# A change to a kernel

A Trainium2 kernel in raw Bass. Each change is traced through the code before it is run; then its result is given, and at the end why.

## The inputs

From the reference program:

~~~python
D_MODEL = 2048
BATCH = 1
SEQ = 256
DEPTH = 2
PLE_DIM = 256
POOL_EXPAND = 2
E_POOL = POOL_EXPAND * D_MODEL
POOL_WINDOWS = (2, 4, 8, 16)
N_POOL_GROUPS = len(POOL_WINDOWS)
G_POOL = E_POOL // N_POOL_GROUPS
N_HEADS = D_MODEL // 128
Q_RANK = 512
KV_RANK = 512
NOPE_DIM = 128
ROPE_DIM = 64
V_DIM = 128
QK_DIM = NOPE_DIM + ROPE_DIM
E_MLA = N_HEADS * V_DIM
ROPE_THETA = 10000.0
Q_BLOCK = 128
SM_SCALE = QK_DIM ** -0.5
NEG_INF = -1e30
EPS = 1e-6
N_POOL_LAYERS = (DEPTH + 1) // 2
N_MLA_LAYERS = DEPTH // 2
MLA_IN_DIM = Q_RANK + KV_RANK + ROPE_DIM + E_MLA
DEPTH_2 = 1
MEM_LEN = 256
HEAD_DIM = 64
A_WIDTH = 3 * D_MODEL // 8
A_HEADS = A_WIDTH // HEAD_DIM
A_PATTERNS = ((128, 1), (512, 4), (2048, 16))
B_WIDTH = D_MODEL // 4
B_HEADS = B_WIDTH // HEAD_DIM
BLOCK_Q = 128
C_HEADS = 4
C_VW = 3 * D_MODEL // 8
C_DV = C_VW // C_HEADS
C_DK = C_DV // 2
C_KW = C_HEADS * C_DK
C_GATE_RANK = 16
C_GATE_TAU = 16.0
C_CHUNK = 64
MIX_WIDTH = A_WIDTH + B_WIDTH + C_VW
def setup_inputs(seed=0):
    out = dict(first_inputs(seed))
    for name, value in second_inputs(seed + 1).items():
        if name != "x":
            out[name + "_2"] = value
    return out
def setup_inputs(seed=0):
    import zlib
    import numpy as np
    out = dict(_drawn_inputs(seed))
    spreads = {}
    factors = {'pool_scale': 2.949,
     'mla_q_norm': 4.87,
     'mla_kv_norm': 3.716,
     'ple_norm': 8.0,
     'mem_norm_2': 8.0,
     'f_bias_2': 64.0,
     'c_gate_b_2': 7.554,
     'c_norm_2': 5.779,
     'norm_cross_2': 8.0,
     'conv_b_2': 38.233,
     'norm_ffn_2': 8.0}
    for name, (base, spread) in spreads.items():
        noise = np.random.default_rng([zlib.crc32(name.encode()), seed]).standard_normal(out[name].shape)
        drawn = base * np.exp(spread * noise) if base else spread * noise
        out[name] = __import__('jax').numpy.asarray(drawn.astype(out[name].dtype))
    for name, factor in factors.items():
        out[name] = (out[name] * factor).astype(out[name].dtype)
    return out
~~~

## The kernel

This version passes the check below. Parts that the changes do not touch are left out, as marked.

~~~python
import math
from collections import defaultdict, namedtuple
from contextlib import ExitStack, contextmanager
import numpy as np
import concourse.bass as bass
from concourse import mybir
F32, F32R, I32 = mybir.dt.float32, mybir.dt.float32r, mybir.dt.int32
ACT = mybir.ActivationFunctionType
ALU = mybir.AluOpType
AXX = mybir.AxisListType.X
D = 2048
T = 256
KT = D // 128
NCH = D // 512
EPS = 1e-6
# ... lines 16 to 19 left out
NOPE, ROPE, VD = 128, 64, 128
A_W, B_W, C_KW, C_VW = 768, 512, 384, 768
A_H, B_H, C_H, C_DK, C_DV = 12, 8, 4, 96, 192
# ... lines 23 to 31 left out
D_FF = 5504
FKT = D_FF // 128
# ... lines 34 to 40 left out
RAW, RING, LEAD = 8, 4, 3
# ... lines 42 to 51 left out
GAIN_TILES = {"pre0": 16, "pre1": 16, "ple0": 16, "ple1": 16, "pool_scale": 32, "q_norm": 4, "kv_norm": 4, "mix": 16,
              "cross": 16, "ffn": 16, "mem": 16, "conv_b": 43, "conv_w0": 43, "conv_w1": 43, "conv_w2": 43}
GAIN = {name: sum(list(GAIN_TILES.values())[:k]) for k, name in enumerate(GAIN_TILES)}
# ... lines 55 to 65 left out
def shape_constants():
    s, t = np.arange(128)[:, None], np.arange(256)[None, :]
    ident = np.eye(128, dtype=np.float32)
# ... lines 69 to 101 left out
class Tally:
    def __init__(self):
        self.n, self.reg, self.per = defaultdict(int), None, {}
    def at(self, name, k=0):
        v = self.n.get(name, 0) + k
        return self.reg * self.per[name] + v if self.reg is not None and self.per.get(name) else v
    def add(self, name, k=1):
        self.n[name] = self.n.get(name, 0) + k
    @contextmanager
    def loop(self, reg, turns, **per):
        begin = dict(self.n)
        self.reg, self.per = reg, per
        yield
        got = {k: v - begin.get(k, 0) for k, v in self.n.items() if v != begin.get(k, 0)}
        assert got == {k: v for k, v in per.items() if v}, f"loop counts {got}, said {per}"
        for k, v in got.items():
            self.n[k] = begin.get(k, 0) + turns * v
        self.reg, self.per = None, {}
def units_of(nkt, width=512):
    if nkt == FKT:
        return [(2 * u, 2 * u + 1) for u in range(19)] + [(k,) for k in range(38, 43)]
    per = 1024 // width if width < 256 else 2
    return [tuple(range(k, min(k + per, nkt))) for k in range(0, nkt, per)]
def build(nc, a, out):
# ... lines 126 to 128 left out
    def S(name):
        if name not in sems:
            sems[name] = ctx.enter_context(nc.semaphore(name))
        return sems[name]
    base = (nc.sbuf_base + 63) // 64 * 64
    limit = nc.sbuf_usable_end
    def at(name, off, shape, dt=F32):
        size = int(np.prod(shape[1:])) * 4
        assert base + off + size <= limit, (name, base + off + size - limit)
        return nc.alloc_sbuf_tensor_at(name, shape, dt, offset=base + off)[:]
# ... lines 139 to 144 left out
    w_hi = fixed("w_hi", [128, RING, 1024], F32R)
    w_lo = fixed("w_lo", [128, RING, 1024], F32R)
    h = fixed("h", [128, 2, D])
    ident = fixed("identity", [128, 128])
    gain = fixed("gain_columns", [128, 512])[:, 0:GAIN_COLS]
    causal = fixed("causal_mask", [128, 256])
    junk = fixed("junk", [128, 512])
    sums = fixed("square_sums", [128, 16, 2, 4])
    ms = fixed("mean_square", [128, 16, 2])
    rt = fixed("root", [128, 16, 2])
    rstd = fixed("rstd", [128, 16, 2])
# ... lines 156 to 158 left out
    def arena(name, off, shape, dt=F32):
        return at(name, A0 + off, shape, dt)
    xhl = arena("x_hi_lo", 0, [128, KT, 2, T], F32R)
    xh, xl = xhl[:, :, 0, :], xhl[:, :, 1, :]
# ... lines 163 to 176 left out
    part = arena("lo_part", 118784, [128, 4, T])
# ... lines 178 to 213 left out
    LG_ = [arena(f"logits{j}", 7680 * j + 5632, [128, 512]) for j in range(4)]
# ... lines 215 to 251 left out
    ge = [arena(f"gla_decay{n}", o, [96, C_H, T]) for n, o in enumerate((8192, 26624))]
    gqs = [arena(f"gla_q_decayed{n}", o, [96, C_H, T]) for n, o in enumerate((12288, 32768))]
    gks = [arena(f"gla_k_decayed{n}", o, [96, C_H, T]) for n, o in enumerate((16384, 36864))]
    gat = arena("gla_attn", 20480, [128, 3, C_H, 128])
    oc = arena("gla_out", 40960, [128, 2, C_H, C_DV])
    osq = arena("gla_squares", 32768, [128, 2, C_H, C_DV])
    cst = arena("gla_stats", 47104, [128, 3, 8])
# ... lines 259 to 267 stand in the diff
    fout = arena("final_out", 8192, [128, 2, D])
    ps = ctx.enter_context(nc.psum_tensor("ps", [128, 8, 512], F32))[:]
    def MM(s, tt):
        return ps[:, 2 * s + tt, :]
    def TB(b):
        return ps[:, 4 + b, :]
    def hi_half(n):
        return ps[:, 4 * n:4 * n + 4, 0:T]
    def lo_half(n):
        return ps[:, 4 * n:4 * n + 4, T:2 * T]
# ... lines 278 to 297 left out
    def products(eng, linear, more=0):
        eng.wait_ge(S("w_used"), UNITS_END[linear] + RING + more)
    def evacuated(eng, linear):
        for back in (2, 1):
            c = CHUNKS_END[linear] - back
            eng.wait_ge(S(f"mm_free{c % 2}"), c // 2 + 2)
    def gate_columns_out(eng):
        for n in (CHUNKS_END["ckv"], CHUNKS_END["ckv"] + 1):
            eng.wait_ge(S(f"mm_free{n % 2}"), n // 2 + 2)
    def chunk_out(eng, linear, c, of=4):
        n = CHUNKS_END[linear] - of + c
        eng.wait_ge(S(f"mm_free{n % 2}"), n // 2 + 2)
    def banks_read(eng, t):
        for b in range(4):
            eng.wait_ge(S(f"t_free{b}"), (t.n["bank"] - b + 3) // 4 + 1)
# ... lines 313 to 317 left out
    MLA = Attention("mla", HEADS, NOPE, VD, 128)
# ... lines 319 to 322 left out
        before = None
        for part in parts:
# ... lines 325 to 339 left out
    def _(sp):
        t = Tally()
        def unit(src, kts, width):
# ... lines 343 to 347 left out
            dst = raw[:, slot, 0:n].rearrange("p (k n) -> p k n", n=width)
            sp.dma_start(dst, src).then_inc(S(f"raw_full{slot}"), 16)
            t.add("unit")
        def chunk(w, nkt, col, width=512):
            for kts in units_of(nkt, width):
                unit(w[:, kts[0]:kts[-1] + 1, bass.ds(col, width)], kts, width)
# ... lines 354 to 366 left out
        for n, kts in enumerate(units_of(KT)):
# ... lines 368 to 377 left out
        with sp.Fori(0, 2) as g, t.loop(g, 2, unit=32):
            for c in range(2):
                chunk(w_pout, 32, g * 1024 + c * 512)
        def columns(w, col=0):
# ... lines 382 to 393 left out
        with sp.Fori(0, 2) as g, t.loop(g, 2, unit=8):
# ... lines 395 to 400 left out
        for col, width in Z_FIRST:
            chunk(w_in2, KT, col, width)
        with sp.Fori(0, 2) as g, t.loop(g, 2, unit=16):
            for c in range(2):
                chunk(w_in2, KT, g * 2 * ZW + (c + 4) * ZW, ZW)
        for col, width in Z_LAST:
# ... lines 407 to 423 left out
        with sp.Fori(0, 10) as g, t.loop(g, 10, unit=16):
# ... lines 425 to 431 left out
        for n in range(4):
            tt, cols = n // 2, slice(n % 2 * 1024, n % 2 * 1024 + 1024)
# ... lines 434 to 437 left out
    def _(pe):
        t = Tally()
        pe.sem_inc(S("w_used"), RING)
# ... lines 441 to 446 left out
        def to_bank(src, f0, tiles=2):
            b = take_bank()
            for k in range(tiles):
                for tt in range(2):
                    f = f0 + k * 128
                    last = pe.transpose(TB(b)[:, k * 256 + tt * 128:k * 256 + tt * 128 + 128], src[:, tt, f:f + 128], ident)
            last.then_inc(S("t_full"), 1)
        def xpose(src, nkt, ready=None):
# ... lines 455 to 458 left out
        def last_banks(n):
            total = t.n["bank"]
            def ready(k):
                if k % 2 == 0:
                    g = total - n + k // 2
                    pe.wait_ge(S(f"t_free{g % 4}"), g // 4 + 2)
            return ready
        def chunk(xhi, xlo, nkt, width=512, ready=None):
            s = t.n.get("chunk", 0) % 2
            pe.wait_ge(S(f"mm_free{s}"), t.at(f"set{s}", 1))
            units = units_of(nkt, width)
            for kts in units:
                slot = t.n.get("unit", 0) % RING
                pe.wait_ge(S("w_lo"), t.at("unit", RAW + 1))
                for n, k in enumerate(kts):
                    if ready:
                        ready(k)
                    wh = w_hi[:, slot, n * width:(n + 1) * width]
                    wl = w_lo[:, slot, n * width:(n + 1) * width]
                    for tt in range(2):
                        tok = slice(tt * 128, tt * 128 + 128)
                        dst = MM(s, tt)[:, 0:width]
                        pe.matmul(dst, xhi[:, k, tok], wh, start=k == 0, stop=False)
                        pe.matmul(dst, xhi[:, k, tok], wl, start=False, stop=False)
                        last = pe.matmul(dst, xlo[:, k, tok], wh, start=False, stop=k == nkt - 1)
                last.then_inc(S("w_used"), 1)
                t.add("unit")
            t.add("chunk")
            t.add(f"set{s}")
            return s
        def feature_chunk(xs, nkt, banks, width=512, ready=None):
            s = t.n.get("chunk", 0) % 2
            pe.wait_ge(S(f"mm_free{s}"), t.at(f"set{s}", 1))
            for kts in units_of(nkt, width):
                slot = t.n.get("unit", 0) % RING
                pe.wait_ge(S("w_lo"), t.at("unit", RAW + 1))
                for n, k in enumerate(kts):
                    if ready:
                        ready(k)
                    for j in range(width // 128):
                        cols = slice(n * width + j * 128, n * width + j * 128 + 128)
                        bank = ps[:, 4 * banks + j, :]
                        pe.matmul(bank, w_hi[:, slot, cols], xs[:, k].rearrange("p s n -> p (s n)"),
                                  start=k == 0, stop=False, skip_group_check=True)
                        last = pe.matmul(bank[:, 0:T], w_lo[:, slot, cols], xs[:, k, 0, :],
                                         start=False, stop=k == nkt - 1, skip_group_check=True)
                last.then_inc(S("w_used"), 1)
                t.add("unit")
# ... lines 507 to 513 stand in the diff
                    source_ready(g)
                to_bank(src, g * 256)
            def ready(k):
                if k % 2 == 0:
                    if k // 2 + 3 < KT // 2:
                        turn(k // 2 + 3)
                    n = first + k // 2
                    pe.wait_ge(S(f"t_free{n % 4}"), n // 4 + 2)
            for g in range(3):
# ... lines 523 to 529 stand in the diff
                chunk(xh, xl, KT)
        def columns(xhi=xh, xlo=xl, nkt=KT, turns=2, ready=None, width=512):
            with pe.Fori(0, turns) as g, t.loop(g, turns, unit=2 * len(units_of(nkt)), chunk=2, set0=1, set1=1):
                for c in range(2):
                    chunk(xhi, xlo, nkt, width, ready if c == 0 else None)
        def split_ready(name, before=0):
            return lambda k: pe.wait_ge(S(name), before + k // 2 + 1) if k % 2 == 0 else None
        ready = split_ready("x_split")
# ... lines 538 to 562 left out
        for c in (-2, -1):
            n = CHUNKS_END["pool"] + c
            pe.wait_ge(S(f"mm_free{n % 2}"), n // 2 + 2)
        pe.wait_ge(S("ident_in"), 16)
        ready_ple = split_ready("p_split")
        columns(yh, yl, 32, ready=lambda k: pe.wait_ge(S("y_lo"), Y_PIECES.index(k) + 1) if k in Y_PIECES else None)
# ... lines 569 to 578 left out
        for tt in range(2):
            last = pe.transpose(TB(b)[0:64, tt * 128:tt * 128 + 128], kpe[:, tt, :], ident)
        last.then_inc(S("t_full"), 1)
# ... lines 582 to 590 left out
        with pe.Fori(0, 2) as g, t.loop(g, 2, unit=8, chunk=4, set0=2, set1=2):
# ... lines 592 to 600 left out
        def attention(parts, chunks):
            def scores(j, head):
# ... lines 603 to 612 left out
                for q, (c0, nk) in enumerate(((0, at.keys0), (at.keys0, 256))):
                    dst, tok = ps[:, s, c0:c0 + nk], slice(q * 128, q * 128 + 128)
# ... lines 615 to 669 left out
        chunk(xh, xl, KT, ready=split_ready("mem_split"))
# ... lines 671 to 685 left out
        for tt in range(2):
# ... lines 687 to 690 left out
        for tt in range(2):
# ... lines 692 to 697 left out
        pe.matmul(TB(b)[0:B_H, 128:256], lf8[:, 1, :], trio[:, 0:128], start=False, stop=True).then_inc(S("t_full"), 1)
        chunk(xh, xl, KT, ZW)
        columns(turns=2, width=ZW)
        for _, width in Z_LAST:
            chunk(xh, xl, KT, width)
        attention([DILATED, FORGETTING], "z")
        for hd in range(C_H):
# ... lines 705 to 709 left out
            last.then_inc(S("t_full"), 1)
# ... lines 711 to 722 left out
        for tt in range(2):
# ... lines 724 to 727 left out
            last.then_inc(S("t_full"), 1)
        for lv in range(8):
# ... lines 730 to 732 left out
            for tt in range(2 if lv else 1):
# ... lines 734 to 738 left out
                last.then_inc(S("t_full"), 1)
# ... lines 740 to 747 left out
        linear(mix, lambda g: pe.wait_ge(S("mix_ready"), 1) if g == (A_W + B_W) // 256 else None,
               lambda: pe.wait_ge(S("gla_out_read"), 1))
        first_chunk(h, lambda g: chunk_out(pe, "out2", g // 2))
        evacuated(pe, "cq")
        attention([CROSS], "cq")
        xpose(cot, 4)
# ... lines 754 to 783 stand in the diff
            chunk(fyh, fyl, FKT, ready=None if c else y_ready)
        assert t.n["unit"] == TOTAL_UNITS and t.n["chunk"] == CHUNKS_END["down"], t.n
    @block.scalar
    def _(act):
        t = Tally()
        def hi(k):
            for _ in range(k):
                u = t.n.get("unit", 0)
                if t.reg is not None or u < TOTAL_UNITS:
                    slot = u % RAW
                    full = 16 * (u // RAW + 1)
                    act.wait_ge(S(f"raw_full{slot}"), t.reg * (t.per["unit"] * 16 // RAW) + full if t.reg is not None else full)
                    act.wait_ge(S("w_used"), t.at("unit", 1))
                    act.activation(w_hi[:, u % RING, :], raw[:, slot, :], ACT.Copy).then_inc(S("w_hi"), 1)
                t.add("unit")
        def chunk(units):
            hi(units)
            s = t.n.get("chunk", 0) % 2
            t.add("chunk")
            act.wait_ge(S("w_used"), t.at("unit", RING - LEAD))
            return s
        def skip(units):
            hi(units)
            t.add("chunk")
        def xpose_hi(dst, nkt, g0=None):
            for g in range(nkt // 2):
                act.wait_ge(S("t_full"), t.at("bank", 1))
# ... lines 811 to 813 left out
                else:
                    for k in range(2):
                        last = act.activation(dst[:, 2 * g + k, :], bank[:, k * 256:k * 256 + 256], ACT.Copy,
                                              scale=gain[:, g0 + 2 * g + k:g0 + 2 * g + k + 1])
                last.then_inc(S("x_hi"), 1)
                t.add("bank")
        def square(src, dst, scale=1.0, width=512):
            if t.n.get("junk"):
                act.wait_ge(S("junk_written"), t.at("junk"))
            act.activation(junk[:, 0:width], src, ACT.Square, scale=scale, accum_out=dst).then_inc(S("junk_written"), 1)
            t.add("junk")
        def first_chunk(g0=None, src=None, slot=None, between=None, features=None):
            for g in range(KT // 2):
                if features is None:
                    xpose_hi(xh[:, 2 * g:2 * g + 2, :], 2, None if g0 is None else g0 + 2 * g)
                else:
                    split_hi(xh, features, g, g0)
                hi(1)
                if between:
                    between(g)
                if src is not None:
                    c, tt = g // 2, g % 2
                    square(src[:, tt, c * 512:(c + 1) * 512], sums[:, slot, tt, c:c + 1])
            if src is not None:
                act.wait_ge(S("junk_written"), t.at("junk"))
                act.sem_inc(S(f"sums{slot}"), 1)
                root(slot)
            s = t.n["chunk"] % 2
# ... lines 842 to 852 stand in the diff
            last.then_inc(S(f"mm_free{s}"), 1)
        def from_bank(dst, src, *more):
            b = t.n["bank"] % 4
            act.wait_ge(S("t_full"), t.at("bank", 1))
            last = act.activation(dst, TB(b)[src], ACT.Copy)
            if more:
                last = act.activation(more[0], TB(b)[src], ACT.Copy, scale=more[1])
            last.then_inc(S(f"t_free{b}"), 1)
# ... lines 861 to 864 left out
            last.then_inc(S("x_hi"), 1)
        act.dma_start(gain, a["gain_columns"]).then_inc(S("gains_in"), 16)
        act.wait_ge(S("gains_in"), 16)
        for g in range(KT // 2):
            if 2 * g in X_PIECES:
                act.wait_ge(S(f"x_in{X_PIECES.index(2 * g)}"), 16)
# ... lines 871 to 883 stand in the diff
        def gate_silu(g, c):
            act.wait_ge(S("gate_in"), 2 * g + c + 1)
            act.activation(sg[:, 4 * c:4 * c + 4, :], gin, ACT.Silu).then_inc(S("gate_silu"), 1)
        def y_hi(n):
            k = slice(Y_PIECES[n], Y_PIECES[n + 1])
            act.activation(yh[:, k, :], y32[:, k, :], ACT.Copy).then_inc(S("y_hi"), 1)
        for g in range(WB):
# ... lines 891 to 893 left out
            if g == 0:
                hi(6)
                act.wait_ge(S("x_mean_square"), 1)
                act.activation(rrow, rrow, ACT.Sqrt).then_inc(S("x_root"), 1)
# ... lines 898 to 919 left out
        act.wait_ge(S("w_used"), RING + UNITS_END["pool"] - 8)
# ... lines 921 to 949 left out
        def split_p(n):
            act.wait_ge(S(f"ple_in{n}"), 16)
            act.activation(ph, pfeat, ACT.Copy).then_inc(S("x_hi"), 1)
# ... lines 953 to 964 left out
        for tt in range(2):
            last = latent(s, tt, 0, MIN_W, 0, 4, 0)
        last.then_inc(S(f"mm_free{s}"), 1)
        s = chunk(8)
        more = Q_RANK - MIN_W
        for tt in range(2):
            latent(s, tt, 0, more, MIN_W, 4, 1)
            last = latent(s, tt, more, MIN_W, Q_RANK, 5, 0)
        last.then_inc(S(f"mm_free{s}"), 1)
        s = chunk(8)
        more = Q_RANK + KV_RANK - 2 * MIN_W
        for tt in range(2):
# ... lines 977 to 979 left out
        last.then_inc(S(f"mm_free{s}"), 1)
        for c in range(4):
            if c == 1:
                root(4)
                root(5)
            if c == 2:
                hi(2)
                from_bank(kpt[0:64], (slice(0, 64), slice(0, 256)))
# ... lines 988 to 995 stand in the diff
                xpose_hi(klh, 4, GAIN["kv_norm"])
        with act.Fori(0, 2) as g, t.loop(g, 2, unit=8, chunk=4):
            for c in range(4):
                read_out(chunk(2), lambda tt: kv[:, tt, bass.ds(g * 2048 + c * 512, 512)], scale=5)
        def attention(parts):
            def step(j, head):
# ... lines 1002 to 1006 left out
                if head(0):
# ... lines 1008 to 1011 left out
                    act.activation(QK[s][0:at.d], TB(s)[0:at.d, :].rearrange("p (m n) -> p m n", m=2), ACT.Copy).then_inc(S("at_TE"), 1)
# ... lines 1013 to 1048 left out
        act.activation(la, la, ACT.Exp, scale=-1.0).then_inc(S("gate_exp"), 1)
# ... lines 1050 to 1054 left out
        with act.Fori(0, 2) as g, t.loop(g, 2, unit=16, chunk=2):
            for c in range(2):
                z_out(chunk(8), g * 2 * ZW + (c + 4) * ZW, ZW)
        for col, width in Z_LAST:
# ... lines 1059 to 1061 left out
        for hd in range(C_H):
            act.wait_ge(S("t_full"), t.at("bank", 1))
            b = t.n["bank"] % 4
            act.activation(gq[:, hd, :], TB(b)[0:C_DK, 0:256], ACT.Copy, scale=C_DK ** -0.5)
            act.activation(gk[:, hd, :], TB(b)[0:C_DK, 256:512], ACT.Copy).then_inc(S(f"t_free{b}"), 1)
# ... lines 1067 to 1074 left out
        for tt in range(2):
# ... lines 1076 to 1078 left out
        def gla_norm(g):
# ... lines 1080 to 1083 left out
            if g == 1:
                act.wait_ge(S("gla_ms"), 1)
                act.activation(cst[:, 1, :], cst[:, 0, :], ACT.Sqrt).then_inc(S("gla_root"), 1)
        act.wait_ge(S("gla_o"), 1)
        first_chunk(between=gla_norm)
        for c in range(1, NCH):
            skip(8)
        products(act, "out2")
        read_out(first_chunk(GAIN["cross"], h, 10), lambda tt: cqt[:, tt, :], scale=10)
        attention([CROSS])
        heads_done(act, "end")
        xpose_hi(xh, 4)
# ... lines 1096 to 1114 stand in the diff
                square(h[:, tt, c * 512:(c + 1) * 512], sums[:, 12, tt, c:c + 1])
        def y_hi(n):
            k = slice(8 * n, min(8 * n + 8, FKT))
            act.wait_ge(S("y_pairs"), 2 * n + 2 if n < 4 else 11)
            act.activation(fyh[:, k, :], fy[:, k, :], ACT.Copy).then_inc(S("fy_hi"), 1)
# ... lines 1120 to 1137 stand in the diff
        act.wait_ge(S("junk_written"), t.at("junk"))
        act.sem_inc(S("sums12"), 1)
        root(12)
    @block.vector
    def _(dve):
        t = Tally()
        dve.sem_inc(S("w_lo"), RAW)
# ... lines 1145 to 1150 stand in the diff
            ins.then_inc(S("dve_chain"), 1)
            t.add("chain")
            dve.wait_ge(S("dve_chain"), t.at("chain"))
        def lo(k):
            for _ in range(k):
                u = t.n.get("unit", 0)
                if t.reg is not None or u < TOTAL_UNITS:
                    dve.wait_ge(S("w_hi"), t.at("unit", 1))
                    dve.tensor_tensor(w_lo[:, u % RING, :], raw[:, u % RAW, :], w_hi[:, u % RING, :].bitcast(F32), ALU.subtract)\
                       .then_inc(S("w_lo"), 1)
                t.add("unit")
        def chunk(units):
            lo(units)
            s = t.n.get("chunk", 0) % 2
            t.add("chunk")
            dve.wait_ge(S("w_used"), t.at("unit", RING - LEAD))
            return s
        def skip(units):
            lo(units)
            t.add("chunk")
        def xpose_lo(dst, hi_part, nkt, g0=None):
            for g in range(nkt // 2):
                dve.wait_ge(S("x_hi"), t.at("xh", 1))
# ... lines 1174 to 1183 left out
                last.then_inc(S(f"t_free{b}"), 1)
                t.add("bank")
                t.add("xh")
        def first_chunk(g0=None, slot=None, between=None, features=None, sem=None):
            for g in range(KT // 2):
                k = slice(2 * g, 2 * g + 2)
                if features is None:
                    xpose_lo(xl[:, k, :], xh[:, k, :], 2, None if g0 is None else g0 + 2 * g)
                else:
                    split_lo(xl, xh, features, g, g0, sem)
                lo(1)
                if between:
                    between(g)
            if slot is not None:
                norm(slot)
            s = t.n["chunk"] % 2
            t.add("chunk")
# ... lines 1201 to 1211 stand in the diff
            inverse(slot)
        def split_lo(dst, hi_part, src, g, g0, sem):
            dve.wait_ge(S("x_hi"), t.at("xh", 1))
            for k in range(2 * g, 2 * g + 2):
                last = dve.scalar_tensor_tensor(dst[:, k, :], src[:, k, :], gain[:, g0 + k:g0 + k + 1], hi_part[:, k, :].bitcast(F32),
                                                ALU.mult, ALU.subtract)
            last.then_inc(S(sem), 1)
            t.add("xh")
        def step(ins):
            ins.then_inc(S("dve_chain"), 1)
            t.add("chain")
        def stepped():
            dve.wait_ge(S("dve_chain"), t.at("chain"))
# ... lines 1225 to 1234 left out
        for tt in range(2):
# ... lines 1236 to 1242 left out
        link(dve.scalar_tensor_tensor(ang, turns_, -(2 * math.pi - 6.28125), ang, ALU.mult, ALU.add))
        link(dve.tensor_scalar(red, ang, math.pi / 2, math.pi, ALU.add, ALU.is_gt))
        link(dve.tensor_scalar(red, red, -2 * math.pi, math.pi / 2, ALU.mult, ALU.add))
        link(dve.tensor_tensor(red, red, ang, ALU.add))
        dve.tensor_scalar(red, red, PI, -PI, ALU.min, ALU.max).then_inc(S("rope_reduced"), 1)
        dve.tensor_scalar(ang, ang, PI, -PI, ALU.min, ALU.max).then_inc(S("rope_reduced"), 1)
# ... lines 1249 to 1258 stand in the diff
            w = WINDOWS[g]
            sw = wsum[g % 2]
            step(dve.tensor_tensor(sw[:, :, PAD:PAD + w - 1], sw[:, :, PAD:PAD + w - 1],
                                   edge[:, g, 0:w - 1].unsqueeze(1).broadcast_to([128, 4, w - 1]), ALU.mult))
            stepped()
            dve.scalar_tensor_tensor(sw[:, :, PAD:], sw[:, :, PAD:], 1.0 / w, uw[:, :, PAD:], ALU.mult, ALU.subtract).then_inc(S("pooled"), 1)
        def pooled_lo(g, c):
# ... lines 1266 to 1270 left out
            dve.sem_inc(S("pooled_lo"), 1)
# ... lines 1272 to 1287 left out
        def y_out(g, c):
            for j in range(4):
                f = 4 * c + j
                n = GAIN["pool_scale"] + 8 * g + f
                last = dve.scalar_tensor_tensor(y32[:, 8 * g + f, :], mixd[:, j, :], gain[:, n:n + 1], sg[:, f, :], ALU.mult, ALU.mult)
            last.then_inc(S("y_done"), 1)
            dve.wait_ge(S("y_done"), 2 * g + c + 1)
        def y_lo(n):
            k = slice(Y_PIECES[n], Y_PIECES[n + 1])
            dve.wait_ge(S("y_hi"), n + 1)
            dve.tensor_tensor(yl[:, k, :], y32[:, k, :], yh[:, k, :].bitcast(F32), ALU.subtract).then_inc(S("y_lo"), 1)
# ... lines 1299 to 1301 left out
        for g in range(WB):
# ... lines 1303 to 1307 left out
            if g == 0:
                lo(5)
                dve.wait_ge(S("x_sum_row"), 1)
                dve.tensor_scalar(rrow, ps[:, 0, 0:T], 1.0 / D, EPS, ALU.mult, ALU.add).then_inc(S("x_mean_square"), 1)
                dve.wait_ge(S("x_mean_square"), 1)
                dve.sem_inc(S("x_sum_read"), 1)
# ... lines 1314 to 1365 left out
        def layer_end(n, slot, mixer):
# ... lines 1367 to 1369 left out
            def update(c):
                cols = slice(c * 512, c * 512 + 512)
# ... lines 1372 to 1449 left out
        for tt in range(2):
# ... lines 1451 to 1457 left out
        def attention(parts):
            def logits(j, head):
                s, (at, hd) = slot(j, 1), head(1)
                dve.wait_ge(S("at_S"), t.at("at", j))
                scale = (NOPE + ROPE if at is MLA else at.d) ** -0.5
                for q, (c0, nk) in enumerate(((0, at.keys0), (at.keys0, 256))):
                    src, dst = ps[:, s, c0:c0 + nk], LG_[s][:, c0:c0 + nk]
# ... lines 1465 to 1473 left out
            def output(j, head):
# ... lines 1475 to 1477 left out
                for q in range(2):
                    src, scale = ps[:, s, q * at.dv:q * at.dv + at.dv], prc[:, s, q:q + 1]
# ... lines 1480 to 1482 left out
                    else:
                        dst, col = {"a": (mix, 0), "b": (mix, A_W), "cross": (cot, 0)}[at.name]
# ... lines 1485 to 1517 left out
        for tt in range(2):
# ... lines 1519 to 1544 left out
        def attn_part(tt, lv, first=False):
            dve.wait_ge(S("t_full"), t.at("bank", 1))
            b = t.n["bank"] % 4
            src = TB(b).rearrange("p (h n) -> p h n", h=C_H)
            if first:
                ins = dve.tensor_tensor(gat[:, tt], src, gmask[:, 0, :].unsqueeze(1).broadcast_to([128, C_H, 128]), ALU.mult)
            elif lv == 0:
                ins = dve.tensor_copy(gat[:, 2], src)
            else:
                ins = dve.copy_predicated(gat[:, tt], gmask[:, lv, :].bitcast(I32).unsqueeze(1).broadcast_to([128, C_H, 128]), src)
            ins.then_inc(S(f"t_free{b}"), 1)
            t.add("bank")
        for tt in range(2):
            attn_part(tt, 0, True)
        banks_read(dve, t)
        def decayed(lv):
            dve.wait_ge(S("gla_e"), lv + 1)
            dve.tensor_tensor(gqs[lv % 2], gq, ge[lv % 2], ALU.mult)
            dve.tensor_tensor(gks[lv % 2], gk, ge[lv % 2], ALU.mult).then_inc(S("gla_s"), 1)
# ... lines 1564 to 1571 left out
        for tt in range(2):
            last = dve.tensor_copy(oc[:, tt], ps[:, 0:4, tt * C_DV:(tt + 1) * C_DV])
        link(last)
        dve.sem_inc(S("gla_out_read"), 1)
        def gla_norm(g):
            if g == 0:
# ... lines 1578 to 1581 left out
                dve.tensor_scalar(cst[:, 0, :], cst[:, 0, :], 1.0 / C_DV, EPS, ALU.mult, ALU.add).then_inc(S("gla_ms"), 1)
# ... lines 1583 to 1592 left out
        def add_chunk(s, col):
            for tt in range(2):
                hc = h[:, tt, bass.ds(col, 512)]
                last = dve.tensor_tensor(hc, hc, MM(s, tt), ALU.add)
            last.then_inc(S(f"mm_free{s}"), 1)
        s = first_chunk(between=gla_norm)
        dve.wait_ge(S("w_used"), t.at("unit", RING - LEAD))
        add_chunk(s, 0)
        for c in range(1, NCH):
            add_chunk(chunk(8), c * 512)
        first_chunk(GAIN["cross"], 10)
        attention([CROSS])
        xpose_lo(xl, xh, 4)
# ... lines 1606 to 1670 stand in the diff
        dve.wait_ge(S("final_gained"), NCH)
        for tt in range(2):
            for c in range(2):
                cols = slice(c * 1024, c * 1024 + 1024)
                dve.tensor_scalar(fout[:, tt, cols], fout[:, tt, cols], rstd[:, 12, tt:tt + 1], None, ALU.mult).then_inc(S("final"), 1)
    @block.gpsimd
    def _(pool):
        t = Tally()
# ... lines 1679 to 1682 left out
        def stage(part, first=None):
            def rows_of(s, hd):
                row = hd + 4 if isinstance(hd, int) and hd < 4 else hd - 4
                pool.tensor_copy(QK[s][64:66, 0, :], cq2[:, bass.ds(hd, 1), :].rearrange("p o n -> p (o n)"))
                pool.tensor_copy(QK[s][64:66, 1, :], ck2[:, bass.ds(row, 1), :].rearrange("p o n -> p (o n)")).then_inc(S("rows_staged"), 1)
# ... lines 1688 to 1711 left out
        def load(dst, src, sem):
            pool.dma_start(dst, src).then_inc(S(sem), 16)
        def layer_end(n):
# ... lines 1715 to 1717 left out
            for c in range(NCH):
                chunk_out(pool, ("pool_out", "mla_out")[n], c)
                cols = slice(c * 512, c * 512 + 512)
# ... lines 1721 to 1740 left out
        for tt in range(2):
# ... lines 1742 to 1776 left out
        for tt in range(2):
# ... lines 1778 to 1782 left out
        for c in range(NCH):
            chunk_out(pool, "down", c)
            cols = slice(c * 512, c * 512 + 512)
# ... lines 1786 to 1807 left out
~~~

## The check

Each version is built for the chip and then run in the instruction-level simulator with its race detector on. The run must end, and the outputs must be finite and agree with the reference within bounds. A version can fail by a data race, a semaphore race, a deadlock, NaN or inf, wrong values, a read of memory that it has not written, or a refusal by the build. The simulator fills memory that was never written with NaN and refuses most reads of bytes that still belong to an earlier tile. The race detector takes semaphore waits and drains, with what follows from them, as order. Queue order serves between TensorE's matmuls and transposes, except in the row-tile case below; on another engine it does not order a compute instruction's write after an earlier compute instruction's read, whatever the distance. It also counts as data races, when nothing orders them, two engines on one PSUM bank and 32-partition quadrant, reads included; two matmuls from different row tiles of one tiling mode into one bank and quadrant; and two Pool instructions in which different Q7 cores both read or both write the same 16 partitions, the cores being counted from each operand's start partition. A wait on an engine's compute instruction covers its earlier compute instructions. Most reads of SBUF or PSUM bytes last written under another tensor's name are refused, padding included.

## Change 1, to the kernel above

~~~diff
--- before.py
+++ after.py
@@ -259,9 +259,11 @@
     cqt = arena("cross_q", 32768, [128, 2, 512])
     cot = arena("cross_out", 36864, [128, 2, 512])
     fy = arena("ffn_y", 32768, [128, FKT, T])
-    fgs = arena("ffn_gate", 109568, [128, 2, 512])
-    fvs = arena("ffn_val", 113664, [128, 2, 512])
+    fpart = arena("ffn_lo_part", 109568, [128, 4, T])
+    fgr = arena("ffn_gate", 113664, [128, 4, T])
     fcv = arena("ffn_conv", 117760, [128, 4, T])
+    frow = arena("ffn_rstd_row", 121856, [128, T])
+    diag, fones = junk[:, 0:256].rearrange("p (t n) -> p t n", n=128), junk[:, 256:384]
     fyl = arena("ffn_y_lo", 32768, [128, FKT, T], F32R)
     fyh = arena("ffn_y_hi", 76800, [128, FKT, T], F32R)
     fgain = arena("final_gain", 0, [128, D])
@@ -507,7 +509,28 @@
             t.add("chunk")
             t.add(f"set{s}")
             return s
-        def first_chunk(src, source_ready=None, width=512, banks_ready=None):
+        def feature_pairs(xhi, xlo, nkt, width=512, ready=None):
+            s = t.n.get("chunk", 0) % 2
+            pe.wait_ge(S(f"mm_free{s}"), t.at(f"set{s}", 1))
+            for kts in units_of(nkt, width):
+                slot = t.n.get("unit", 0) % RING
+                pe.wait_ge(S("w_lo"), t.at("unit", RAW + 1))
+                for n, k in enumerate(kts):
+                    if ready:
+                        ready(k)
+                    for j in range(width // 128):
+                        cols = slice(n * width + j * 128, n * width + j * 128 + 128)
+                        wh, wl = w_hi[:, slot, cols], w_lo[:, slot, cols]
+                        dst = MM(s, j // 2)[:, (j % 2) * T:(j % 2) * T + T]
+                        pe.matmul(dst, wh, xhi[:, k, :], start=k == 0 and j % 2 == 0, stop=False, skip_group_check=True)
+                        pe.matmul(dst, wh, xlo[:, k, :], start=False, stop=False, skip_group_check=True)
+                        last = pe.matmul(dst, wl, xhi[:, k, :], start=False, stop=k == nkt - 1, skip_group_check=True)
+                last.then_inc(S("w_used"), 1)
+                t.add("unit")
+            t.add("chunk")
+            t.add(f"set{s}")
+            return s
+        def first_chunk(src, source_ready=None, width=512, banks_ready=None, run=chunk):
             first = t.n["bank"]
             def turn(g):
                 if source_ready:
@@ -523,7 +546,7 @@
                 turn(g)
             if banks_ready:
                 banks_ready()
-            chunk(xh, xl, KT, width, ready)
+            run(xh, xl, KT, width, ready)
         def linear(src, source_ready=None, banks_ready=None):
             first_chunk(src, source_ready, banks_ready=banks_ready)
             for _ in range(3):
@@ -754,30 +777,23 @@
         ready = last_banks(2)
         for c in range(NCH):
             chunk(xh, xl, 4, ready=ready if c == 0 else None)
-        first_chunk(h, lambda g: chunk_out(pe, "co", g // 2))
-        def to_features(src, width, s, v):
-            pe.wait_ge(S(f"mm_free{s}"), v)
-            for k2 in range(2):
-                to_bank(src, k2 * 256, min(2, width // 128 - 2 * k2))
-        def gate_out(width):
-            s = t.n["chunk"] % 2
-            to_features(fgs, width, s, t.at(f"set{s}", 1))
-        def up_turn(width, next_width):
-            chunk(xh, xl, KT, width)
-            gate_out(width)
-            chunk(xh, xl, KT, next_width)
-            s = t.n["chunk"] % 2
-            to_features(fvs, width, s, t.at(f"set{s}", 1))
-        with pe.Fori(0, 9) as g, t.loop(g, 9, unit=16, chunk=2, set0=1, set1=1, bank=4, bank0=1, bank1=1, bank2=1, bank3=1):
-            up_turn(512, 512)
-        up_turn(512, 384)
-        chunk(xh, xl, KT, 384)
-        gate_out(384)
-        s = (t.n["chunk"] - 1) % 2
-        value_out = s, t.at(f"set{s}", 1)
+        first_chunk(h, lambda g: chunk_out(pe, "co", g // 2), run=feature_pairs)
+        banks_read(pe, t)
+        def rstd_row(k):
+            if k == 8:
+                pe.wait_ge(S("ffn_diag"), 1)
+                chunk_out(pe, "co", 3)
+                for tt in range(2):
+                    last = pe.matmul(ps[:, 0, tt * 128:tt * 128 + 128], fones, diag[:, tt, :], start=True, stop=True)
+                last.then_inc(S("ffn_row"), 1)
+        feature_chunk(xhl, KT, 1, ready=rstd_row)
+        pe.wait_ge(S("ffn_row_read"), 1)
+        with pe.Fori(0, 9) as g, t.loop(g, 9, unit=16, chunk=2, set0=1, set1=1):
+            feature_chunk(xhl, KT, 0)
+            feature_chunk(xhl, KT, 1)
+        feature_chunk(xhl, KT, 0, 384)
+        feature_chunk(xhl, KT, 1, 384)
         def y_ready(k):
-            if k == 8:
-                to_features(fvs, 384, *value_out)
             if k % 8 == 0:
                 pe.wait_ge(S("fy_lo"), k // 8 + 1)
         for c in range(NCH):
@@ -842,11 +858,11 @@
             t.add("chunk")
             act.wait_ge(S("w_used"), t.at("unit", RING - LEAD))
             if src is not None:
-                act.wait_ge(S(f"rstd{slot}"), 1)
+                act.wait_ge(S("rstd"), slot)
             return s
         def root(slot):
-            act.wait_ge(S(f"mean_square{slot}"), 1)
-            act.activation(rt[:, slot, :], ms[:, slot, :], ACT.Sqrt).then_inc(S(f"root{slot}"), 1)
+            act.wait_ge(S("mean_square"), slot)
+            act.activation(rt[:, slot, :], ms[:, slot, :], ACT.Sqrt).then_inc(S("root"), 1)
         def read_out(s, dst, func=ACT.Copy, scale=None, width=512):
             for tt in range(2):
                 last = act.activation(dst(tt), MM(s, tt)[:, 0:width], func, scale=1.0 if scale is None else rstd[:, scale, tt:tt + 1])
@@ -871,13 +887,12 @@
             split_hi(xh, xt, g, GAIN["pre0"])
             hi(1)
         hi(LEAD)
-        def lo_part_out(banks):
-            n = t.n.get("chunk", 0)
+        def lo_part_out(banks, dst=part, nt=4):
             t.add("chunk")
             act.wait_ge(S("w_used"), t.at("unit", RING - LEAD))
-            if n:
-                act.wait_ge(S(f"mm_free{(n - 1) % 2}"), (n - 1) // 2 + 2)
-            act.activation(part, lo_half(banks), ACT.Copy).then_inc(S("lo_part"), 1)
+            act.wait_ge(S("part_free"), t.at("part", 1))
+            act.activation(dst, lo_half(banks)[:, 0:nt, :], ACT.Copy).then_inc(S("lo_part"), 1)
+            t.add("part")
         def pooled_hi(g, c):
             act.wait_ge(S("pooled"), 2 * g + c + 1)
             act.activation(phl[:, 4 * c:4 * c + 4, 0, :], wsum[g % 2][:, :, PAD:], ACT.Copy).then_inc(S("pooled_hi"), 1)
@@ -988,8 +1003,8 @@
                 xpose_hi(qlh, 4, GAIN["q_norm"])
             col = c * MIN_W + MIN_W - more - ROPE
             read_out(chunk(6 if c == 2 else 8), lambda tt: gm[:, tt, col:col + MIN_W], ACT.Silu, scale=3, width=MIN_W)
-        act.wait_ge(S("rstd4"), 1)
-        act.wait_ge(S("rstd5"), 1)
+        act.wait_ge(S("rstd"), 4)
+        act.wait_ge(S("rstd"), 5)
         for c in range(6):
             read_out(chunk(2), lambda tt: qt[:, tt, c * 512:(c + 1) * 512], scale=4)
             if c == 0:
@@ -1096,19 +1111,18 @@
         for c in range(NCH):
             skip(2)
         products(act, "co")
-        read_out(first_chunk(GAIN["ffn"], h, 11), lambda tt: fgs[:, tt, :], scale=11)
-        def silu_conv(width):
+        read_out(first_chunk(GAIN["ffn"], h, 11), lambda tt: fgr[:, 2 * tt:2 * tt + 2, :].rearrange("p k n -> p (k n)"))
+        def silu_conv(nt):
             act.wait_ge(S("conv_done"), t.at("conv", 1))
-            act.activation(fcv[:, 0:width // 128, :], fcv[:, 0:width // 128, :], ACT.Silu).then_inc(S("conv_silu"), 1)
+            act.activation(fcv[:, 0:nt, :], fcv[:, 0:nt, :], ACT.Silu).then_inc(S("conv_silu"), 1)
             t.add("conv")
-            t.add("bank", 4)
-        def up_turn(width, next_width, units=8):
-            skip(units)
-            hi(4)
-            silu_conv(width)
-            read_out(chunk(4), lambda tt: fgs[:, tt, 0:next_width], scale=11, width=next_width)
-        with act.Fori(0, 9) as g, t.loop(g, 9, unit=16, chunk=2, conv=1, bank=4):
-            up_turn(512, 512)
+        with act.Fori(0, 9) as g, t.loop(g, 9, unit=16, chunk=2, conv=1, part=2):
+            hi(5)
+            silu_conv(4)
+            hi(3)
+            lo_part_out(1, fpart)
+            hi(8)
+            lo_part_out(0, fpart)
         def square_out(c):
             chunk_out(act, "down", c)
             for tt in range(2):
@@ -1120,18 +1134,23 @@
         for n in range(2):
             y_hi(n)
             hi(2)
-        up_turn(512, 384, 4)
+        hi(1)
+        silu_conv(4)
+        hi(3)
+        lo_part_out(1, fpart)
         for n in range(2, 4):
             y_hi(n)
             hi(2)
         hi(4)
-        t.add("chunk")
+        lo_part_out(0, fpart[:, 0:3, :], 3)
+        hi(5)
+        silu_conv(3)
         hi(3)
-        silu_conv(384)
+        lo_part_out(1, fpart[:, 0:3, :], 3)
         for n in range(4, 6):
             y_hi(n)
         for c in range(NCH):
-            skip(len(units_of(FKT)) - (0 if c else 3))
+            skip(len(units_of(FKT)))
             if c:
                 square_out(c - 1)
         square_out(NCH - 1)
@@ -1145,6 +1164,7 @@
         for name in ("mm_free0", "mm_free1", "t_free0", "t_free1", "t_free2", "t_free3"):
             dve.sem_inc(S(name), 1)
         dve.sem_inc(S("gated"), 2)
+        dve.sem_inc(S("part_free"), 1)
         dve.sem_inc(S("at_done"), 4)
         dve.sem_inc(S("at_PTE"), 4)
         def link(ins):
@@ -1201,11 +1221,11 @@
             return s
         def mean(slot, width, cols=NCH):
             link(dve.reduce_sum(ms[:, slot, :], sums[:, slot, :, 0:cols], AXX))
-            dve.tensor_scalar(ms[:, slot, :], ms[:, slot, :], 1.0 / width, EPS, ALU.mult, ALU.add).then_inc(S(f"mean_square{slot}"), 1)
+            dve.tensor_scalar(ms[:, slot, :], ms[:, slot, :], 1.0 / width, EPS, ALU.mult, ALU.add).then_inc(S("mean_square"), 1)
         def inverse(slot):
-            dve.wait_ge(S(f"root{slot}"), 1)
-            dve.reciprocal(rstd[:, slot, :], rt[:, slot, :]).then_inc(S(f"rstd{slot}"), 1)
-            dve.wait_ge(S(f"rstd{slot}"), 1)
+            dve.wait_ge(S("root"), slot)
+            dve.reciprocal(rstd[:, slot, :], rt[:, slot, :]).then_inc(S("rstd"), 1)
+            dve.wait_ge(S("rstd"), slot)
         def norm(slot, width=D):
             dve.wait_ge(S(f"sums{slot}"), 1)
             mean(slot, width)
@@ -1249,10 +1269,12 @@
         def chunk_sum(dst, banks):
             n = t.n.get("chunk", 0)
             t.add("chunk")
-            dve.wait_ge(S("lo_part"), n + 1)
+            dve.wait_ge(S("lo_part"), t.at("part", 1))
             step(dve.tensor_tensor(dst, hi_half(banks), part, ALU.add))
             stepped()
             dve.sem_inc(S(f"mm_free{n % 2}"), 1)
+            dve.sem_inc(S("part_free"), 1)
+            t.add("part")
         def by_rstd(x):
             return dve.tensor_tensor(x, x, rrow.unsqueeze(1).broadcast_to([128, 4, T]), ALU.mult)
         def mean_of_window(g):
@@ -1606,65 +1628,106 @@
         for c in range(NCH):
             add_chunk(chunk(2), c * 512)
         first_chunk(GAIN["ffn"], 11)
-        def up_turn(width, tile, then, units=8):
-            nt = width // 128
-            s = chunk(units)
-            for tt in range(2):
-                last = dve.tensor_scalar(fvs[:, tt, 0:width], MM(s, tt)[:, 0:width], rstd[:, 11, tt:tt + 1], None, ALU.mult)
-            last.then_inc(S(f"mm_free{s}"), 1)
-            lo(min(then, 1))
-            b0 = t.n["bank"] % 4
-            bank = lambda k: TB((b0 + k // 2) % 4)[:, (k % 2) * 256:(k % 2) * 256 + 256]
+        dve.memset(fones, 1.0)
+        for tt in range(2):
+            last = dve.tensor_scalar(diag[:, tt, :], ident, rstd[:, 11, tt:tt + 1], None, ALU.mult)
+        link(last)
+        dve.sem_inc(S("ffn_diag"), 1)
+        lo(2)
+        dve.wait_ge(S("ffn_row"), 1)
+        link(dve.tensor_copy(frow, ps[:, 0, 0:T]))
+        dve.sem_inc(S("ffn_row_read"), 1)
+        gate_columns = t.n["chunk"] - 1
+        dve.wait_ge(S(f"mm_free{gate_columns % 2}"), gate_columns // 2 + 2)
+        def by_frow(x, nt):
+            link(dve.tensor_tensor(x[:, 0:nt, :], x[:, 0:nt, :], frow.unsqueeze(1).broadcast_to([128, nt, T]), ALU.mult))
+        def conv(nt, tile):
             col = lambda name, k: gain[:, bass.ds(tile + (GAIN[name] + k), 1)]
-            dve.wait_ge(S("t_full"), t.at("bank", 2))
+            by_frow(fgr, nt)
+            lo(1)
             for k in range(nt):
-                last = dve.tensor_scalar(fcv[:, k, :], bank(k), col("conv_w2", k), col("conv_b", k), ALU.mult, ALU.add)
+                last = dve.tensor_scalar(fcv[:, k, :], fgr[:, k, :], col("conv_w2", k), col("conv_b", k), ALU.mult, ALU.add)
             link(last)
-            lo(min(then, 1))
+            lo(1)
             for k in range(nt):
-                last = dve.scalar_tensor_tensor(fcv[:, k, 1:T], bank(k)[:, 0:T - 1], col("conv_w1", k), fcv[:, k, 1:T], ALU.mult, ALU.add)
+                last = dve.scalar_tensor_tensor(fcv[:, k, 1:T], fgr[:, k, 0:T - 1], col("conv_w1", k), fcv[:, k, 1:T], ALU.mult, ALU.add)
             link(last)
-            lo(min(then, 1))
+            lo(1)
             for k in range(nt):
-                last = dve.scalar_tensor_tensor(fcv[:, k, 2:T], bank(k)[:, 0:T - 2], col("conv_w0", k), fcv[:, k, 2:T], ALU.mult, ALU.add)
-                if k == 1:
-                    last.then_inc(S(f"t_free{b0}"), 1)
+                last = dve.scalar_tensor_tensor(fcv[:, k, 2:T], fgr[:, k, 0:T - 2], col("conv_w0", k), fcv[:, k, 2:T], ALU.mult, ALU.add)
             link(last)
-            dve.sem_inc(S(f"t_free{(b0 + 1) % 4}"), 1)
             dve.sem_inc(S("conv_done"), 1)
-            t.add("bank", 2)
+        def silu_by_rstd(nt):
+            dve.wait_ge(S("conv_silu"), t.at("conv", 1))
             t.add("conv")
-            if then > 3:
-                skip(then - 3)
-            dve.wait_ge(S("t_full"), t.at("bank", 2))
-            dve.wait_ge(S("conv_silu"), t.at("conv"))
-            for k2 in range(2):
-                n = min(2, nt - 2 * k2)
-                b = t.n["bank"] % 4
-                ins = dve.tensor_tensor(fy[:, bass.ds(tile + 2 * k2, n), :], fcv[:, 2 * k2:2 * k2 + n, :],
-                                        TB(b)[:, 0:n * 256].rearrange("p (k n) -> p k n", n=256), ALU.mult)
-                ins.then_inc(S("y_pairs") if k2 else S(f"t_free{b}"), 1)
-                t.add("bank")
-            dve.wait_ge(S("y_pairs"), t.at("pair", 1))
-            dve.sem_inc(S(f"t_free{b}"), 1)
+            by_frow(fcv, nt)
+        def up_sum(dst, banks, nt):
+            s = (t.n["chunk"]) % 2
+            t.add("chunk")
+            dve.wait_ge(S("lo_part"), t.at("part", 1))
+            t.add("part")
+            link(dve.tensor_tensor(dst[:, 0:nt, :], hi_half(banks)[:, 0:nt, :], fpart[:, 0:nt, :], ALU.add))
+            dve.sem_inc(S(f"mm_free{s}"), 1)
+        def gate_sum(nt):
+            up_sum(fgr, 0, nt)
+            dve.sem_inc(S("part_free"), 1)
+        def y_out(nt, tile):
+            dve.tensor_tensor(fy[:, bass.ds(tile, nt), :], fcv[:, 0:nt, :], fpart[:, 0:nt, :], ALU.mult).then_inc(S("y_pairs"), 1)
             t.add("pair")
-        with dve.Fori(0, 9) as g, t.loop(g, 9, unit=16, chunk=2, chain=3, bank=4, conv=1, pair=1):
-            up_turn(512, g * 4, 8)
+            dve.wait_ge(S("y_pairs"), t.at("pair"))
+            dve.sem_inc(S("part_free"), 1)
         def y_lo(n):
             k = slice(8 * n, min(8 * n + 8, FKT))
             dve.wait_ge(S("fy_hi"), n + 1)
             dve.tensor_tensor(fyl[:, k, :], fy[:, k, :], fyh[:, k, :].bitcast(F32), ALU.subtract).then_inc(S("fy_lo"), 1)
-        for n in range(2):
-            y_lo(n)
+        conv(4, 0)
+        lo(1)
+        silu_by_rstd(4)
+        lo(2)
+        up_sum(fpart, 1, 4)
+        lo(1)
+        y_out(4, 0)
+        lo(7)
+        gate_sum(4)
+        with dve.Fori(0, 8) as g, t.loop(g, 8, unit=16, chunk=2, chain=7, conv=1, pair=1, part=2):
+            lo(1)
+            conv(4, g * 4 + 4)
             lo(2)
-        up_turn(512, 36, 8, units=4)
-        for n in range(2, 4):
-            y_lo(n)
+            silu_by_rstd(4)
             lo(2)
-        lo(4)
-        up_turn(384, 40, 3, units=0)
-        for n in range(4, 6):
-            y_lo(n)
+            up_sum(fpart, 1, 4)
+            lo(1)
+            y_out(4, g * 4 + 4)
+            lo(7)
+            gate_sum(4)
+        lo(1)
+        conv(4, 36)
+        lo(2)
+        y_lo(0)
+        silu_by_rstd(4)
+        lo(2)
+        up_sum(fpart, 1, 4)
+        lo(1)
+        y_out(4, 36)
+        lo(1)
+        y_lo(1)
+        lo(3)
+        y_lo(2)
+        lo(3)
+        gate_sum(3)
+        lo(1)
+        conv(3, 40)
+        lo(2)
+        y_lo(3)
+        silu_by_rstd(3)
+        lo(2)
+        up_sum(fpart, 1, 3)
+        lo(1)
+        y_out(3, 40)
+        lo(1)
+        y_lo(4)
+        lo(1)
+        y_lo(5)
         for c in range(NCH):
             add_chunk(chunk(len(units_of(FKT)) - (0 if c else 3)), c * 512)
         norm(12)
~~~

### Trace

1. Hunks, in order.
- Tensors: fgs/fvs give way to fpart (109568), fgr (113664), frow (121856 to 122880), and diag/fones as views of junk. fcv is kept.
- PE: new feature_pairs, and first_chunk takes run=.
- PE FFN: transposes removed; rstd_row writes bank 0, then alternating feature_chunk on banks 4-7 and 0-3.
- ACT and DVE: rstd/root/mean_square become single semaphores counted by slot; lo_part_out uses part_free and a "part" tally.
- ACT FFN: hi, silu_conv and lo_part_out re-spaced; tail rewritten.
- DVE: part_free seeded to 1; chunk_sum uses "part"; FFN rewritten as conv, silu_by_rstd, up_sum, gate_sum, y_out; tail rewritten.

2. feature_pairs: does the second tile in a bank lose its sum? `start=k == 0 and j % 2 == 0` makes j=0 clear the whole bank. j=1 at columns 256-511 starts without the flag, finds its bits clear and overwrites, which the Trainium skill gives in "PSUM — Partial Sum Buffer". No later start falls in that bank. read_out copies MM(s, tt) into fgr tiles 2tt and 2tt+1, matching j//2 and j%2.

3. Row of rstd: fones.T @ diag gives rstd[n] on every partition. DVE writes diag and fones in junk after norm(11) waited for sums11, which ACT raises after its squares finished. `link(last)` precedes the ffn_diag increment, so both writes are complete. PE waits for ffn_diag. DVE's read of ident is ordered behind the PE transposes through t_full and x_hi.

4. Is bank 0 free for the row? `chunk_out(pe, "co", 3)` covers it if co's last chunk was on set 0, so that the pairs lie in banks 2 and 3. The parity of CHUNKS_END["co"] is in lines left out; the wait written agrees with that layout. Later, `pe.wait_ge(S("ffn_row_read"), 1)` keeps the row until read, and banks 4-7 were cleared by banks_read.

5. Shared slot semaphores: one engine increments each, in its queue's order, so slot k is met by the k-th increment if the slots run 1, 2, 3... without gaps. The printed uses (3, 4, 5, 10, 11, 12) fit; the others are left out.

6. Memory: fyh covers 76800 to 120832, so tiles 32-42 lie over fpart, fgr and fcv. y_hi(4) and y_hi(5) wait for y_pairs 11, the last y_out, so those buffers are dead when overwritten. y_hi(0..3) end at 109568, the start of fpart. This overlap is guarded, and it makes the 11 necessary.

7. Unit counts. Count from val chunk 0 as unit 0. `RING - LEAD` in both chunk functions means both engines enter 3 units ahead, so the next hi and lo are unit 3. `dve.wait_ge(S("w_hi"), t.at("unit", 1))` makes lo of unit u wait for hi of unit u.
First DVE pass: lo(2) 3,4; row; conv 5,6,7; lo(1) 8; silu; lo(2) 9,10; up_sum; 11; y_out; 12-18; gate_sum.
ACT turn 0: hi(5) 3-7; silu; hi(3) 8-10; lo_part 1; hi(8) 11-18; lo_part 0.
PE needs unit 4 before rstd_row at k=8, and lo(2) supplies it. DVE needs 5,6,7 for conv before ACT waits on conv_done; hi(5) has given them. Unit 11 comes after lo_part_out(1), with no wait in front. No cycle here.

8. Middle trip (DVE g=0): 19; conv 20-22; 23,24; silu; 25,26; up_sum; 27; y_out; 28-34; gate_sum. ACT turn 1: 19-23; silu; 24-26; lo_part; 27-34. Unit 24 is behind silu_conv, but conv_done has already been raised. Chain per trip is 4+1+1+1 = 7, and units are 1+3+2+2+1+7 = 16, as declared. DVE's eight trips end at unit 146; ACT's nine turns end at 146 as well.

9. Tail on ACT: y_hi(0), 147,148; y_hi(1), 149,150; 151; silu; 152-154; lo_part 1; y_hi(2), 155,156; y_hi(3), 157,158; 159-162; lo_part 0; hi(5) 163-167; silu_conv(3); hi(3) 168-170; lo_part 1; then `for n in range(4, 6): y_hi(n)`; then skip(24), which starts with hi of unit 171.

10. Tail on DVE: 147; conv 148-150; 151,152; y_lo(0); silu; 153,154; up_sum; 155; y_out(4, 36), the tenth pair; 156; y_lo(1); 157-159; y_lo(2); 160-162; gate_sum(3); 163; conv 164-166; 167,168; y_lo(3); silu; 169,170; up_sum(fpart, 1, 3); lo(1) is unit 171; y_out(3, 40), the eleventh pair.

11. Does unit 171 get its hi? ACT after hi of 170 reaches y_hi(4): `act.wait_ge(S("y_pairs"), 2 * n + 2 if n < 4 else 11)`. Pairs stand at 10: one from the first pass, eight from the loop, one from tile 36. The eleventh is y_out(3, 40), issued after `lo(1)` on DVE. That lo waits for w_hi of unit 171, issued only in skip after y_hi(5). Each waits for the other.

12. Check of the off-by-one. DVE before that y_out: 16 + 128 + 25 = 169 units. ACT before y_hi(4): 144 + 2+2+1+3+2+2+4+5+3 = 168. Through the first down chunk both reach 192 (DVE 16+128+27+21, ACT 168+24), which equals 8+144+16+24, so the leads agree and the gap of one is real. The guard `u < TOTAL_UNITS` does not skip it, since down has 96 units from 168 on. No other printed line raises w_hi or y_pairs.

13. Remaining places: earlier tail waits (y_hi(3) needs 8 pairs, y_lo(3) needs fy_hi 4) are met. Tiles 40-42 and the nt=3 slices fit.

14. Weighing: the parity and slot numbering rest on unseen lines and show no contradiction. The cycle in step 11 holds on every schedule: ACT stalls on y_pairs 11, DVE on w_hi, and PE then waits for fy_lo or w_lo. The forecast is that the run reaches the end of the FFN up projection and hangs.

Verdict before the run: it deadlocks (chance of passing: 4 in 100).

### Result

The version deadlocked.

~~~text
DeadlockException: Deadlock detected!
simulate(): machine quiescent with 41 timeline(s) still parked — deadlock:
  core 0 I-11390: parked on SemWait { wait: SyncWait { sync_type: semaphore, id: 101, ant_name: Some("w_lo"), wait_mode: sem_ge_imm, wait_value: Some(768), wait_reg: None }, receive_overhead_ns: 29 }
  core 0 I-15636: parked on SemWait { wait: SyncWait { sync_type: semaphore, id: 210, ant_name: Some("y_pairs"), wait_mode: sem_ge_imm, wait_value: Some(11), wait_reg: None }, receive_overhead_ns: 8 }
  core 0 I-19078: parked on SemWait { wait: SyncWait { sync_type: semaphore, id: 173, ant_name: Some("w_hi"), wait_
~~~

## Trying a fix

Step 11 found it: `y_pairs` 11 is ACT's `y_hi(4)`, `w_lo` 768 is PE's wait; the cut `w_hi` line is likely DVE's `lo(1)` before `y_out(3, 40)`. The eleventh pair must precede that `lo`; swapping them there leaves every unit count unchanged.

~~~diff
--- before.py
+++ after.py
@@ -1723,7 +1723,6 @@
         lo(2)
         up_sum(fpart, 1, 3)
-        lo(1)
         y_out(3, 40)
-        lo(1)
+        lo(2)
         y_lo(4)
         lo(1)
~~~

`y_out(3, 40)` then needs only `up_sum`, already linked, so `y_pairs` reaches 11 and ACT passes both last `y_hi` calls into `skip`, which supplies units 171 to 173. Unit 172 needs PE past unit 168, which is free to run. DVE still issues two `lo` units there, so the leads stay equal. What remains is a race or wrong value in the down projection that the hang hid; the printed waits show none. Chance of passing: 86 in 100.

The patched version passed the check.

The pass confirms that the eleventh pair comes ahead of unit 171; it says nothing of a chip, where the patched version was not run. This cures the cycle and gives up only that `lo` ahead of the product. The swap keeps the totals, while the `lo` units ahead of the last `y_out` fall from 169 to 168. That SP loads units 171 to 173 in time for `hi` rests on left-out lines, which the pass accepts. "must precede that `lo`" is too strong: `hi(1)` before `y_hi(4)` would also break the cycle. "needs only `up_sum`" is false: `y_out` also reads `fcv`, linked in `by_frow`.

## Why change 1 failed

The rule is that a set of semaphore waits can be met only if no wait depends, through any chain of waits and in-order queues, on an instruction behind itself. Before the change, ACT's `hi(3)` ahead of its last `silu_conv(384)` matched the three `lo` calls of DVE's `up_turn(384, 40, 3, units=0)`. A chip would be harmed too: the Trainium skill's debugging page lists an unsatisfiable set of semaphore waits as a cause of hangs (not run).

The trace in hindsight. The forecast was right. Steps 9 to 12 decided it: 169 `lo` units ahead of the last `y_out` against 168 `hi` units ahead of `y_hi(4)`; recounted, both hold. Step 7 is false where it says "with no wait in front": `lo_part_out` waits on `w_used` and `part_free`, and `hi` waits on `raw_full` and `w_used`; these do not make the cycle. Steps 4 and 5 rested on left-out lines, the chunk parity and the slot numbering; the patched version keeps that code, so the check accepts both. Step 14 left PE at `fy_lo` or `w_lo`; the message shows `w_lo`.

To carry over. When paired prefetch calls on two engines are re-spaced, count the units each engine has issued at every wait on the other; a consumer must not ask for a unit that its partner issues only after a wait on the consumer's own later instruction.
